# A change to a kernel

A Trainium2 kernel in raw Bass. Each change is traced through the code before it is run; then its result is given, and at the end why.

## The inputs

From the reference program:

~~~python
D_MODEL = 1024
BATCH = 1
SEQ = 256
DEPTH = 1
DEC_BATCH = 8
DEC_SEQ = 4
PAST_LEN = 2048
PAGE_SIZE = 128
HG_HEADS = 8
HG_DK = 128
HG_DV = 128
HG_DIM = HG_HEADS * HG_DK
HG_CHUNK = 32
SSD_EXPAND = 2
SSD_INNER = SSD_EXPAND * D_MODEL
SSD_HEADDIM = 64
SSD_HEADS = SSD_INNER // SSD_HEADDIM
SSD_GROUPS = 4
SSD_HPG = SSD_HEADS // SSD_GROUPS
SSD_STATE = 128
CONV_K = 4
CONV_DIM = SSD_INNER + 2 * SSD_GROUPS * SSD_STATE
SSD_CHUNK = 64
N_EXPERTS = 32
TOP_K = 4
D_FF = D_MODEL
SWIGLU_LIMIT = 7.0
SWIGLU_ALPHA = 1.702
MOE_BLOCK = 128
ALPHA = (2.0 * DEPTH) ** 0.25
BETA = (8.0 * DEPTH) ** -0.25
LN_EPS = 1e-5
RMS_EPS = 1e-6
IN_SPLITS = (HG_DIM, HG_DIM, HG_DIM, HG_DIM, SSD_INNER, CONV_DIM, SSD_HEADS, D_MODEL, D_MODEL)
N_IN = sum(IN_SPLITS)
kernel_name = 'hgrn2_mamba2_moe_deepnorm_step'
~~~

The reference program's inputs, by name, type and shape:

~~~text
x_prompt: float32 [1, 256, 1024]
x_sample: float32 [8, 4, 1024]
state_hgrn: float32 [1, 8, 8, 128, 128]
state_ssm: float32 [1, 8, 32, 64, 128]
state_conv: float32 [1, 8, 3, 3072]
hg_lower_bounds: float32 [1, 1024]
w_in: float32 [1, 1024, 11296]
hg_norm_w: float32 [1, 1024]
hg_proj: float32 [1, 1024, 1024]
conv_w: float32 [1, 4, 3072]
conv_b: float32 [1, 3072]
dt_bias: float32 [1, 32]
a_log: float32 [1, 32]
d_skip: float32 [1, 32]
ssd_norm_w: float32 [1, 2048]
ssd_proj: float32 [1, 2048, 1024]
w_out: float32 [1, 1024, 1024]
ln1_g: float32 [1, 1024]
ln1_b: float32 [1, 1024]
router_w: float32 [1, 1024, 32]
router_b: float32 [1, 32]
w_gu: float32 [1, 32, 1024, 2048]
b_gu: float32 [1, 32, 2048]
w_down: float32 [1, 32, 1024, 1024]
b_down: float32 [1, 32, 1024]
ln2_g: float32 [1, 1024]
ln2_b: float32 [1, 1024]
~~~

## The kernel

This version passes the check below. Parts that the changes do not touch are left out, as marked.

~~~python
# ... lines 1 to 3 stand in the diff
F32 = mybir.dt.float32
BF16 = mybir.dt.bfloat16
I32 = mybir.dt.int32
U32 = mybir.dt.uint32
ALU = mybir.AluOpType
ACT = mybir.ActivationFunctionType
AX_X = mybir.AxisListType.X
P = 128
D = 1024
SEQ = 256
NB, NS = 8, 4
T = SEQ + NB * NS
TILES = ((0, 128), (128, 128), (256, 32))
KD = D // P
# ... lines 18 to 24 left out
CT = XBC // P
XT_ = INNER // P
# ... lines 27 to 33 stand in the diff
LN_EPS, RMS_EPS = 1e-5, 1e-6
C_Q, C_F, C_V, C_G, C_Z = 0, D, 2 * D, 3 * D, 4 * D
# ... lines 36 to 39 left out
CW = 512
# ... lines 41 to 46 left out
class Steps:
# ... lines 48 to 50 left out
        self.eng = eng
        return self
    def __call__(self, ins):
        ins.then_inc(self.sem, 1)
        self.n = self.n + 1
        self.eng.wait_ge(self.sem, self.n)
@contextmanager
def turns(eng, first, end, *counts):
    base = [s.n - first * per for s, per in counts]
    with eng.Fori(first, end) as i:
        for (s, per), b in zip(counts, base):
            s.n = i * per + b
        yield i
    for (s, per), b in zip(counts, base):
        s.n = b + end * per
def build(nc, x_prompt, x_sample, state_hgrn, state_ssm, state_conv, hg_lower_bounds, w_in, hg_norm_w, hg_proj,
# ... lines 67 to 70 left out
    base = (nc.sbuf_base + 31) // 32 * 32
    def at(name, kb, shape, dt=F32):
        return nc.alloc_sbuf_tensor_at(name, shape, dt, offset=base + int(kb * 1024))
    def S(name):
        return ctx.enter_context(nc.semaphore(name))
# ... lines 76 to 81 left out
    with ctx:
        ps = ctx.enter_context(nc.psum_tensor("ps", [P, 8, 512], F32))
        ident = at("ident", 96, [P, P])
        tri = at("tri", 96.5, [P, P])
        ones = at("ones", 97, [P, P])
# ... lines 87 to 94 left out
        prow = at("prow", 100.5, [P, 1])
# ... lines 96 to 148 left out
        dstep, astep, pstep = Steps(S("dve_step")), Steps(S("act_step")), Steps(S("pool_step"))
        stored = 0
        with nc.Block() as block:
# ... lines 152 to 170 left out
            def _(pool):
# ... lines 172 to 187 left out
                for r in range(4):
                    pstep(g.affine_select(out=cmask[32 * r:32 * r + 32, :], in_=ones[32 * r:32 * r + 32, 0:CH],
                                    compare_op=ALU.is_ge, fill=0.0, base=0, pattern=[[1, CH]],
                                    channel_multiplier=-1))
# ... lines 192 to 401 left out
        xres = at("xres", 154, [P, 3, D])
# ... lines 403 to 489 left out
        m_w = [S(f"expert_piece_loaded{i}") for i in range(RING)]
        m_re, m_ok = S("first_experts_reloaded"), S("first_experts_right")
        t_wr, t_b3 = S("router_loaded"), S("expert_bias_parts_ready")
        t_vt, t_gs, t_gb = S("ln_vectors_transposed"), S("router_weights_scaled"), S("router_offsets_ready")
        nc.clear_and_free_semaphores(projecting)
# ... lines 495 to 501 stand in the diff
        t_eb, t_tb, t_tab = S("block_experts_ready"), S("block_table_row"), S("block_table_ready")
        t_e, t_ex, t_y = S("top_values_ready"), S("top_exp_ready"), S("residual_scaled")
        m_f = S("expert_piece_used")
# ... lines 505 to 521 stand in the diff
        onesb = at("onesb", 98.25, [P, P], BF16)
        tri3 = at("tri3", 98.5, [32, 3, 32], BF16)
        id3x = at("id3x", 98.75, [32, 3, 32], BF16)
        j64 = at("j64", 99, [P, 5])
        ix8 = at("ix8", 99.0625, [P, 3, 8], U32)
# ... lines 527 to 535 stand in the diff
        bvec = at("bvec", 100.875, [P, E_])
        wr = at("wr", 101, [P, KD, E_])
# ... lines 538 to 542 left out
        nmu = at("nmu", 103.46875, [P, 3])
        nmr = at("nmr", 103.5, [P, 3])
        lgo = at("lgo", 103.53125, [P, 3, E_])
        lg = at("lg", 97.5, [P, 3, E_])
# ... lines 547 to 555 stand in the diff
        eg = at("eg", 196.5, [P, 3, TOPK, E_])
        bg3 = at("bg3", 199, [96, 2 * D], BF16)
        bd3 = at("bd3", 203, [96, D], BF16)
        id3 = at("id3", 205, [96, E_], BF16)
        lngr = at("lngr", 205.25, [16, P])
        dest = at("dest", 205.125, [P, 3, E_])
        gm = at("gm", 205.5, [P, 3, E_])
        psel = at("psel", 205.875, [P, 3, BLK], BF16)
        tab = at("tab", 206.25, [1, 96], I32)
        TAB_N, TAB_F = 64, 65
        esel = at("esel", 206.625, [96, BLK], BF16)
# ... lines 567 to 612 stand in the diff
            return x[:, :, SEQ:T].rearrange("p h (c s) -> p h c s", s=NS)
        bands = [slice(32 * i, 32 * i + 32) for i in range(4)]
        def group(n):
            return n % 2, n // 2
        with nc.Block() as block:
            @block.sync
            def _(sp):
# ... lines 620 to 670 left out
                def piece(e, i, n, sem):
                    src, dst, r = (w_gu, wgu[n], 256 * i) if i < 4 else (w_down, wdn[n], 512 * (i - 4))
                    rows = 256 if i < 4 else 512
                    sp.dma_start(dst[:], src[0, bass.ds(e, 1), r:r + rows, :].rearrange("a (p k) n -> p (a k) n", p=P)).then_inc(sem, 16)
                sp.wait_ge(s_out, 96)
                for t in range(2):
                    sp.dma_start(xres[:, t, :], x_prompt[0, P * t:P * t + P, :]).then_inc(g_xr, 16)
                sp.dma_start(xres[0:32, 2, :], x_sample.rearrange("b s d -> (b s) d")).then_inc(g_xr, 16)
# ... lines 679 to 681 left out
                for band in bands[0:3]:
                    sp.dma_start(bgs[band, :], b_gu[0]).then_inc(t_b, 16)
# ... lines 684 to 692 left out
                for n in range(2):
                    sp.wait_ge(g_s, 6 + 2 * n)
                    sp.dma_start(ring[n][:], hg_proj[0].rearrange("(k p) n -> p k n", p=P)[:, :, CW * n:CW * n + CW]).then_inc(s_w[n], 16)
                for i in range(2, 4):
                    piece(0, i, i, m_w[i])
                for n in range(2):
                    sp.wait_ge(g_h, 4 + 4 * n)
                    sp.dma_start(ring[n][:], w_out[0].rearrange("(k p) n -> p k n", p=P)[:, :, CW * n:CW * n + CW]).then_inc(s_w[n], 16)
                piece(0, 4, 4, m_w[4])
                sp.wait_ge(g_mx, 5)
                piece(1, 0, 6, m_w[6])
# ... lines 704 to 709 stand in the diff
                    e0, e1 = expert(sp, 0), expert(sp, 1)
                    for i in range(RING):
                        sp.wait_ge(m_w[i], 16)
                        piece(e0 if i < 6 else e1, i % 6, i, m_re)
                    sp.wait_ge(m_re, 16 * RING)
# ... lines 715 to 738 stand in the diff
                        sp.dma_start(y_prompt[0, P * t:P * t + P, CW * h:CW * h + CW], yacc[:, t, CW * h:CW * h + CW]).then_inc(s_out, 16)
                    if t == 0:
                        y_s = y_sample.rearrange("b s d -> (b s) d")
                        for q in range(4):
                            sp.dma_start(y_s[:, 256 * q:256 * q + 256], yq[bands[q], :]).then_inc(s_out, 16)
                sp.wait_ge(s_out, 96 + 16 * 8)
            @block.gpsimd
            def _(pool):
# ... lines 747 to 763 left out
                for b in range(NB):
                    pool.wait_ge(r_tr, 4 * b + 4)
                    g.tensor_tensor(hst[b % 4][:], hst[b % 4][:], dec[:].rearrange("p (i b) -> p i b", b=NB)[:, :, b:b + 1]
                                    .broadcast_to([P, XT_, SN]), ALU.mult).then_inc(r_dc, 1)
# ... lines 768 to 772 left out
                for t in range(2):
                    x = xdt[:, t, :].rearrange("p (h d) -> p h d", d=SP_)
                    g.tensor_tensor(x, x, dtmp[:, t, :].unsqueeze(2).broadcast_to([P, SH, SP_]), ALU.mult).then_inc(r_w, 1)
                pool.wait_ge(h_oi, 1)
                for i in range(2):
                    g.tensor_tensor(vm[i][:], vts[:, i, :].unsqueeze(1).broadcast_to([P, NB, P]),
                                    bs2[:].unsqueeze(2).broadcast_to([P, NB, P]), ALU.mult).then_inc(h_vm, 1)
                for half in range(2):
                    for c in range(2):
                        s = Sb[half][:, :, 4 * c:4 * c + 4, :]
                        g.tensor_tensor(s, s, lst[:, 4 * c:4 * c + 4, 8 + 4 * half:12 + 4 * half].rearrange("p h b -> p b h").unsqueeze(3)
                                        .broadcast_to([P, 4, 4, P]), ALU.mult).then_inc(h_sd, 1)
                pstep(g.tensor_copy(trib[:], tri[:]))
                pstep(g.tensor_copy(onesb[:], ones[:]))
                pstep(g.iota(j64[:], [[BLK, 5]], base=0, channel_multiplier=0, allow_small_or_imprecise_dtypes=True))
                pstep(g.tensor_copy(tri3[:], tri[0:32, 0:32].unsqueeze(1).broadcast_to([32, 3, 32])))
# ... lines 789 to 794 stand in the diff
                    pstep(g.tensor_copy(part3[32:64, :], whole[32:64, :]))
                    pstep(g.tensor_copy(part3[64:96, :], whole[64:96, :]))
                    pstep(g.tensor_tensor(whole[64:96, :], whole[64:96, :], part3[64:96, :], ALU.subtract))
# ... lines 798 to 801 left out
                h2 = xres[0:96, 2, :]
                pool.wait_ge(t_c, 1)
                g.tensor_tensor(hres[0:96, :], h2, hp2[:], ALU.subtract).then_inc(t_r, 1)
# ... lines 805 to 827 stand in the diff
                a = nc.scalar
                astep.on(act)
# ... lines 830 to 853 left out
                a.activation(dabs[:], dabs[:], ACT.Ln, bias=1.0).then_inc(q_dt, 1)
# ... lines 855 to 979 left out
                for h in range(HH):
# ... lines 981 to 983 left out
                    a.activation(onT[:, h, :], ps[:, h % 4, 0:T], ACT.Copy, scale=hgw[:, h:h + 1]).then_inc(h_nc, 1)
                for i in range(I_GB + 5, I_END):
                    evacuate(i)
                def turned(j):
                    t, n, b = TURN[j]
                    t0, rows = TILES[t]
                    act.wait_ge(t_ht, j + 1)
                    a.copy(hTr[:, 4 * n:4 * n + 4, t0:t0 + rows], ps[:, b, 0:4 * rows].rearrange("p (k s) -> p k s", s=rows)).then_inc(t_hc, 1)
# ... lines 992 to 995 left out
                def cast(t, i, n, residual):
                    cols = slice(CW * n, CW * n + CW)
                    act.wait_ge(t_r, residual)
                    a.copy(hp0[t][:, i, cols], hres[:, cols]).then_inc(t_c, 1)
# ... lines 1000 to 1002 left out
                act.wait_ge(t_h, 1)
                a.copy(hp2[:], xres[0:96, 2, :]).then_inc(t_c, 1)
# ... lines 1005 to 1007 left out
                act.wait_ge(t_r, 1)
                for band in bands[1:3]:
                    a.copy(hp2[band, :], hres[band, :]).then_inc(t_c, 1)
                for n in range(2):
                    act.wait_ge(t_h, 2 + n)
                    a.copy(hp0[0][:, 0, CW * n:CW * n + CW], xres[:, 0, CW * n:CW * n + CW]).then_inc(t_c, 1)
                act.wait_ge(t_r, 2)
                a.copy(hp2[64:96, :], hres[64:96, :]).then_inc(t_c, 1)
# ... lines 1016 to 1018 left out
                for q in range(4):
                    last = a.activation(yq[bands[q], :], xres[0:32, 2, 256 * q:256 * q + 256], ACT.Copy, scale=ALPHA)
                last.then_inc(t_y, 1)
                cast(0, 2, 0, 5)
# ... lines 1023 to 1037 stand in the diff
                a.copy(xe[:].rearrange("p f h j -> p (f h j)"), ps[:, B_XT, :]).then_inc(m_xc, 1)
                act.wait_ge(t_e, 1)
                a.activation(gt4[:], gt4[:], ACT.Exp).then_inc(t_ex, 1)
                a.activation(yacc[:, 1, :], xres[:, 1, :], ACT.Copy, scale=ALPHA).then_inc(t_y, 1)
# ... lines 1042 to 1072 stand in the diff
                    a.activation(fvar[:, t:t + 1], fvar[:, t:t + 1], ACT.Sqrt).then_inc(f_q, 1)
            @block.vector
            def _(dve):
                v = nc.vector
                dstep.on(dve)
                v.tensor_tensor(lb4[:, 0, :], lbv, lbv, ALU.subtract).then_inc(h_lb, 1)
# ... lines 1079 to 1084 left out
                for r in range(2):
                    v.tensor_tensor(dtb8[:, r], dta[0:32, 2, :].rearrange("p (i r) -> p r i", r=2)[:, r, :].unsqueeze(2).broadcast_to([32, XT_, NB]),
                                    bsel[:].unsqueeze(1).broadcast_to([32, XT_, NB]), ALU.mult).then_inc(q_dx, 1)
# ... lines 1088 to 1103 left out
                for j in range(12):
# ... lines 1105 to 1107 left out
                    v.tensor_tensor(xdt[0:rows, t, GW * q:GW * q + GW].rearrange("p (h d) -> p h d", d=SP_),
                                    ps[0:rows, q, :].rearrange("p (h d) -> p h d", d=SP_),
                                    dtv[0:rows, t, HPG * q:HPG * q + HPG].unsqueeze(2).broadcast_to([rows, HPG, SP_]), ALU.mult).then_inc(q_xv, 1)
# ... lines 1111 to 1245 left out
                def gated(n):
                    half, t = group(n)
                    cols = slice(512 * half, 512 * half + 512)
# ... lines 1249 to 1328 left out
                def normal(t, cols):
                    rows = TILES[t][1]
                    return v.scalar_tensor_tensor(xres[0:rows, t, cols], xres[0:rows, t, cols], var[0:rows, t:t + 1], lnb[0:rows, cols], ALU.mult, ALU.add)
                def choose(j, t, b):
                    rows = TILES[t][1]
                    dve.wait_ge(t_lg, j + 1)
# ... lines 1335 to 1340 left out
                    v.tensor_reduce(msk[0:rows, t, :], eq[0:rows, t, :, :].rearrange("p k e -> p e k"), AX_X, ALU.max).then_inc(t_mk, 1)
                both = (slice(0, CW), slice(CW, D))
# ... lines 1343 to 1352 left out
                v.tensor_copy(xres[64:96, 2, :], xres[0:32, 2, :]).then_inc(t_h, 1)
# ... lines 1354 to 1358 left out
                for cols in both:
                    normal(0, cols).then_inc(t_h, 1)
                evict(4)
# ... lines 1362 to 1393 stand in the diff
                    dstep(v.tensor_scalar(dsel[:].unsqueeze(2), dest[:, :, bass.ds(e, 1)], boff[:, 0:1], None, ALU.subtract))
                    v.tensor_tensor(psel[:], jcol[:].unsqueeze(1).broadcast_to([P, 3, BLK]), dsel[:].unsqueeze(2).broadcast_to([P, 3, BLK]),
                                    ALU.is_equal).then_inc(m_p, 1)
# ... lines 1397 to 1403 left out
                def run(b, odd, pair):
                    e = expert(dve, b)
                    dve.wait_ge(m_p, b + 1)
                    if not odd:
                        dstep(v.memset(gsel[:, :, 1, :], 0.0))
                    v.tensor_tensor(gsel[:, :, 1 if odd else 0, :], psel[:], gm[:, :, bass.ds(e, 1)].broadcast_to([P, 3, BLK]), ALU.mult).then_inc(m_g, 1)
                    v.tensor_copy(esel[:], id3[:, bass.ds(e, 1)].broadcast_to([96, BLK])).then_inc(m_g, 1)
                    dstep(v.tensor_scalar(boff[:], boff[:], float(BLK), None, ALU.add))
                    dve.wait_ge(m_x, b + 1)
                    dve.wait_ge(m_g, b * 2 + 2)
                    tokens(expert(dve, b + 1))
                    if pair is not None:
# ... lines 1416 to 1432 stand in the diff
                dve.wait_ge(t_ex, 1)
                dstep(v.tensor_reduce(gsum[:], gt4[:], AX_X, ALU.add))
                dstep(v.reciprocal(gsum[:], gsum[:]))
                dstep(v.tensor_tensor(gt4[:], gt4[:], gsum[:].unsqueeze(2).broadcast_to([P, 3, TOPK]), ALU.mult))
                for t, (_, rows) in enumerate(TILES):
                    dstep(v.tensor_tensor(eg[0:rows, t, :, :], eq[0:rows, t, :, :], gt4[0:rows, t, :].unsqueeze(2).broadcast_to([rows, TOPK, E_]), ALU.mult))
# ... lines 1439 to 1446 stand in the diff
                    v.scalar_tensor_tensor(y, y, 1.0, ps[:, b, 0:y.shape[-1]], ALU.mult, ALU.add, accum_out=acc).then_inc(f_a, 1)
                def mean(t):
                    dve.wait_ge(f_a, 2 * t + 3)
                    lstep(v.tensor_tensor(nmu[:, t:t + 1], fsum[:, 2 * t:2 * t + 1], fsum[:, 2 * t + 1:2 * t + 2], ALU.add))
                    v.tensor_scalar(nmu[:, t:t + 1], nmu[:, t:t + 1], -1.0 / D, None, ALU.mult).then_inc(f_c, 1)
                def weigh2(t):
                    return v.scalar_tensor_tensor(yacc[:, t, :], yacc[:, t, :], nmu[:, t:t + 1], lnw2[:], ALU.add, ALU.mult)
                def spread(j, t):
                    dve.wait_ge(f_v, (1, 2, 3)[j])
                    v.tensor_scalar(fvar[:, t:t + 1], fsq[:, t:t + 1], 1.0 / D, LN_EPS, ALU.mult, ALU.add).then_inc(f_r, 1)
# ... lines 1457 to 1459 left out
                def normal2(t):
                    for cols in both:
                        v.scalar_tensor_tensor(yacc[:, t, cols], yacc[:, t, cols], fvar[:, t:t + 1], lnb2[:, cols], ALU.mult, ALU.add).then_inc(f_y, 1)
                final(yq[:], B_S, 0, fsum[:, 4:5])
# ... lines 1464 to 1487 stand in the diff
            @block.tensor
            def _(pe):
# ... lines 1490 to 1821 left out
                def turn(j, evicted):
# ... lines 1823 to 1828 left out
                    last.then_inc(t_ht, 1)
                def logits(t, b, ks, copied):
# ... lines 1831 to 1834 left out
                    if k == KD - 1:
                        last.then_inc(t_lg, 1)
# ... lines 1837 to 1849 left out
                pe.wait_ge(t_hc, 3)
                turn(4, 5)
# ... lines 1852 to 1885 stand in the diff
                        last = m.transpose(ps[:, B_XT, f * P:(f + 1) * P], src[:, f // 2, f % 2, :], ident[:])
                    last.then_inc(m_xt, 1)
                def turn_a():
                    src = av_[:].rearrange("q (p k) -> q k p", k=4)
                    for f in range(4):
                        last = m.transpose(ps[:, B_AT, f * P:(f + 1) * P], src[:, f, :], ident[:])
                    last.then_inc(m_at, 1)
# ... lines 1893 to 1907 left out
                            pe.wait_ge(m_sa, n + (j - 2))
                        (prompt(j, B_S + j % 3) if j < 4 else samples(B_S + j % 3)).then_inc(m_s, 1)
# ... lines 1910 to 1916 stand in the diff
                            scatter(pair * NSC)
                        if i == 4:
                            pe.wait_ge(m_g, b * 2 + 2)
                            for bank, col in ((B_G, 0), (B_U, D)):
                                for h in range(2):
                                    last = m.matmul(ps[half[h], bank, :], esel[:], bg3[:, col + CW * h:col + CW * h + CW], start=False, stop=True)
# ... lines 1923 to 1936 stand in the diff
                            for k in range(2):
                                f, hx = 2 * (i % 2) + k, i // 2
                                for bank, col in ((B_G, 0), (B_U, D)):
                                    for h in range(2):
                                        last = m.matmul(ps[half[h], bank, :], xe[:, f, hx, :],
                                                        wgu[n][:, k, col + CW * h:col + CW * h + CW], start=(i == 0 and k == 0), stop=False)
                        else:
                            for k in range(4):
                                for h in range(2):
                                    last = m.matmul(ps[half[h], B_Y, :], aT[:, k, i - 4, :], wdn[n][:, k, CW * h:CW * h + CW],
                                                    start=(i == 4 and k == 0), stop=False)
                        if i == 5:
# ... lines 1949 to 1965 stand in the diff
                prompt(0, B_S + 1).then_inc(f_s, 1)
                prompt(1, B_S + 2).then_inc(f_s, 1)
                pe.wait_ge(f_k, 1)
                pe.wait_ge(f_a, 1)
                m.matmul(ps[:, B_Y, 0:1], selq[:], fsum[:, 4:5], start=True, stop=True).then_inc(f_m, 1)
                prompt(2, B_G).then_inc(f_s, 1)
                prompt(3, B_U).then_inc(f_s, 1)
                pe.wait_ge(f_v, 2)
                m.matmul(ps[:, B_Y, 1:2], selq[:], fsq[:, 2:3], start=True, stop=True).then_inc(f_m, 1)
# ... lines 1975 to 1994 left out
~~~

## The check

Each version is built for the chip and then run in the instruction-level simulator with its race detector on. The run must end, and the outputs must be finite and agree with the reference within bounds. A version can fail by a data race, a semaphore race, a deadlock, NaN or inf, wrong values, a read of memory that it has not written, or a refusal by the build. The simulator fills memory that was never written with NaN and refuses most reads of bytes that still belong to an earlier tile.

## Change 1, to the kernel above

~~~diff
--- before.py
+++ after.py
@@ -1,3 +1,4 @@
+import math
 from contextlib import ExitStack, contextmanager
 import concourse.bass as bass
 from concourse import mybir
@@ -27,7 +28,7 @@
 CK = 4
 E_, TOPK = 32, 4
 BLK = 64
-RING = 8
+RING = 9
 NBLK = (T * TOPK + E_ * (BLK - 1)) // BLK
 LIMIT, SALPHA = 7.0, 1.702
 ALPHA = 2.0 ** 0.25
@@ -495,7 +496,8 @@
         t_b = S("expert_biases_loaded")
         t_ht, t_hc = S("mix_transposed"), S("mix_transposed_copied")
         ln_r, ln_s, t_h = S("ln_variance_ready"), S("ln_rooted"), S("h_ready")
-        t_c, t_r = S("h_part_cast"), S("h_residual_ready")
+        t_c, t_r, t_q = S("h_part_cast"), S("h_residual_ready"), S("last_h_residual_ready")
+        t_z = S("last_h_part_ready")
         t_k = S("router_constants_ready")
         t_lg, t_mk = S("logits_ready"), S("choices_ready")
         t_c2, t_cm = S("sample_counts_ready"), S("token_counts_ready")
@@ -505,17 +507,18 @@
         m_p, m_g = S("block_tokens_selected"), S("block_gates_selected")
         m_x, m_xs, m_xt, m_xc = S("block_gathered"), S("block_copied"), S("block_transposed"), S("block_transposed_copied")
         m_u = S("gate_up_ready")
-        m_gl, m_sg, m_a = S("gate_limited"), S("gate_sigmoid_ready"), S("activation_ready")
+        m_sg, m_a = S("gate_sigmoid_ready"), S("activation_ready")
         m_at, m_ac = S("activation_transposed"), S("activation_copied")
         m_gt, m_gc = S("pair_gates_transposed"), S("pair_gates_copied")
         m_yc = S("block_output_copied")
         m_s, m_sa = S("scattered"), S("scattered_added")
         f_w, f_k = S("ln2_loaded"), S("sample_sums_selector_ready")
         f_s, f_a, f_m = S("last_pair_scattered"), S("last_pair_added"), S("sample_sums_ready")
+        f_n = S("sample_mean_ready")
         f_c, f_v, f_r, f_q = S("ln2_mean_ready"), S("ln2_squares_ready"), S("ln2_variance_ready"), S("ln2_rooted")
         f_y = S("y_ready")
         lstep = Steps(S("last_dve_step"))
-        buf_kb = (64, 80, 116, 132, 32, 48, 0, 16)
+        buf_kb = (64, 80, 116, 132, 32, 48, 0, 16, 166)
         wgu = [at(f"wGU{i}", kb, [P, 2, 2 * D]) for i, kb in enumerate(buf_kb)]
         wdn = [at(f"wD{i}", kb, [P, 4, D]) for i, kb in enumerate(buf_kb)]
         trib = at("trib", 98, [P, P], BF16)
@@ -527,9 +530,6 @@
         id4 = at("id4", 99.1875, [P, 3, TOPK])
         gt4 = at("gt4", 99.25, [P, 3, TOPK])
         gsum = at("gsum", 99.3125, [P, 3])
-        nbl = at("nbl", 99.5, [P, E_])
-        binc = at("binc", 99.625, [P, E_])
-        bexc = at("bexc", 99.75, [P, E_])
         ebc = at("ebc", 99.875, [P, 1])
         lngT = at("lngT", 100.625, [P, 16])
         gvec = at("gvec", 100.75, [P, E_])
@@ -547,9 +547,9 @@
         mx8 = at("mx8", 97.875, [P, 3, 8])
         hp0 = [at("hp0", 148, [P, 3, D], BF16), at("hp1", 187, [P, 3, D], BF16)]
         hp2 = at("hp2", 193, [96, D], BF16)
-        hres = at("hres", 174, [P, D])
+        hres = at("hres", 183, [P, D])
         yacc = at("yacc", 154, [P, 2, D])
-        hTr = at("hTr", 178, [P, KD, T])
+        hTr = at("hTr", 174, [P, KD, T])
         bgs = at("bgs", 178, [96, 2 * D])
         bds = at("bds", 186, [96, D])
         eq = at("eq", 195, [P, 3, TOPK, E_])
@@ -567,46 +567,49 @@
         dsel = at("dsel", 206.75, [P, 3])
         boff = at("boff", 206.78125, [P, 1])
         msk = at("msk", 206.8125, [P, 3, E_], BF16)
-        cum2 = at("cum2", 207, [96, E_])
         fl2 = at("fl2", 207.125, [1, 2])
         rbr = at("rbr", 207.375, [P, E_])
-        nb5 = at("nb5", 178, [P, E_, 5])
+        nb5 = at("nb5", 198, [P, E_, 5])
+        blocks = at("blocks", 182, [P, 1 + 5 * E_])
+        nidb = at("nidb", 198.6875, [P, P], BF16)
+        jcol1 = at("jcol1", 207.5, [P, BLK])
+        dsl = at("dsl", 195, [P, 3, E_])
         gsel = at("gsel", 163, [P, 3, 2, BLK])
         gT = at("gT", 164.5, [P, T])
-        gl = at("gl", 166, [P, CW])
-        up = at("up", 168, [P, CW])
-        sg = at("sg", 170, [P, CW])
-        av_ = at("act_values", 172, [P, CW])
-        ysb = [at(f"ysb{i}", 174 + 2 * i, [P, CW]) for i in range(2)]
-        xs = at("xs", 178, [P, CW])
-        xe = at("xe", 180, [P, 4, 2, BLK])
-        aT = at("aT", 182, [P, 4, 2, BLK])
-        lnw2 = at("lnw2", 104, [P, D])
-        lnb2 = at("lnb2", 108, [P, D])
-        yq = at("yq", 112, [P, 256])
-        lnw4 = at("lnw4", 113, [P, 256])
-        lnb4 = at("lnb4", 114, [P, 256])
-        selq = at("selq", 115, [P, P])
+        xs = at("xs", 104, [P, CW])
+        xe = at("xe", 106, [P, 4, 2, BLK])
+        aT = at("aT", 108, [P, 4, 2, BLK])
+        up = at("up", 110, [P, CW])
+        sg = at("sg", 112, [P, CW])
+        av_ = at("act_values", 114, [P, CW])
+        ysb = [at(f"ysb{i}", 183 + 2 * i, [P, CW]) for i in range(2)]
+        yq = at("yq", 101, [P, 256])
+        selq = at("selq", 102, [P, P])
+        lnw2 = at("lnw2", 148, [P, D])
+        lnb2 = at("lnb2", 187, [P, D])
+        lnw4 = at("lnw4", 193, [P, 256])
+        lnb4 = at("lnb4", 194, [P, 256])
         fsum = at("fsum", 162, [P, 8])
         fsq = at("fsq", 162.0625, [P, 8])
         fvar = at("fvar", 162.125, [P, 8])
-        lnq = at("lnq", 166, [P, D])
-        junkq = at("junkq", 170, [P, 256])
+        lnq = at("lnq", 104, [P, D])
+        junkq = at("junkq", 108, [P, 256])
         MIX = ((2, 0, 0), (0, 0, 1), (2, 1, 2), (0, 1, 3), (1, 0, 0), (1, 1, 1))
         TURN = ((2, 0, 6), (2, 1, 7), (0, 0, 4), (0, 1, 5), (1, 0, 4), (1, 1, 5))
         NSC = 5
-        TURNS = (NBLK - 1) // 4
+        TURNS = (NBLK - 1) // 6
+        SGMAX = 1.0 / (1.0 + math.exp(-SALPHA * LIMIT))
         B_X, B_XT, B_G, B_U, B_Y, B_S = 0, 1, 2, 3, 4, 5
         B_GT, B_AT = B_S, B_S + 1
         def last_block(eng):
             return eng.value_load(tab[0:1, TAB_N:TAB_N + 1], min_val=0, max_val=NBLK - 1)
         def expert(eng, b):
             return eng.value_load(tab[0:1, bass.ds(b, 1)], min_val=0, max_val=E_ - 1)
-        def four(eng, it, left, body, r=0):
-            with eng.If(it * 4 + r < left):
+        def six(eng, it, left, body, r=0):
+            with eng.If(it * 6 + r < left):
                 body(it, r)
-                if r < 3:
-                    four(eng, it, left, body, r + 1)
+                if r < 5:
+                    six(eng, it, left, body, r + 1)
         def chunks32(x):
             return x[:, :, 0:SEQ].rearrange("p h (c s) -> p h c s", s=CH)
         def chunks4(x):
@@ -704,6 +707,9 @@
                 sp.wait_ge(g_mx, 6)
                 piece(0, 5, 5, m_w[5])
                 piece(1, 1, 7, m_w[7])
+                sp.wait_ge(t_lg, 3)
+                sp.wait_ge(t_h, 5)
+                piece(1, 2, 8, m_w[8])
                 sp.wait_ge(t_tab, 3)
                 wrong = sp.value_load(tab[0:1, TAB_F:TAB_F + 1], min_val=0, max_val=2)
                 with sp.If(wrong > 0):
@@ -715,24 +721,23 @@
                 sp.sem_inc(m_ok, 1)
                 end = last_block(sp)
                 e = expert(sp, 1)
-                for i in range(2, 6):
-                    sp.wait_ge(m_f, i - 1)
-                    piece(e, i, (6 + i) % RING, m_w[(6 + i) % RING])
-                sp.wait_ge(t_h, 5)
-                sp.wait_ge(t_ht, 6)
+                for g in range(RING, 12):
+                    sp.wait_ge(m_f, g - RING + 1)
+                    piece(e, g - 6, g % RING, m_w[g % RING])
+                def reload(it, r):
+                    e = expert(sp, it * 6 + (r + 2))
+                    for i in range(6):
+                        g = 12 + 6 * r + i
+                        sp.wait_ge(m_f, it * 36 + (g - RING + 1))
+                        piece(e, i, g % RING, m_w[g % RING])
+                with sp.Fori(0, TURNS) as it:
+                    six(sp, it, end - 1, reload)
+                sp.wait_ge(m_x, end + 2)
                 sp.dma_start(lnw2[:], row(ln2_g[0])).then_inc(f_w, 16)
                 sp.dma_start(lnb2[:], row(ln2_b[0])).then_inc(f_w, 16)
                 for q in range(4):
                     sp.dma_start(lnw4[bands[q], :], ln2_g[0, 256 * q:256 * q + 256].partition_broadcast(32)).then_inc(f_w, 16)
                     sp.dma_start(lnb4[bands[q], :], ln2_b[0, 256 * q:256 * q + 256].partition_broadcast(32)).then_inc(f_w, 16)
-                def reload(it, r):
-                    e = expert(sp, it * 4 + (r + 2))
-                    for i in range(6):
-                        g = 12 + 6 * r + i
-                        sp.wait_ge(m_f, it * 24 + (g - 7))
-                        piece(e, i, g % RING, m_w[g % RING])
-                with sp.Fori(0, TURNS) as it:
-                    four(sp, it, end - 1, reload)
                 for t in range(2):
                     for h in range(2):
                         sp.wait_ge(f_y, 2 * t + h + 2)
@@ -789,6 +794,9 @@
                 g.tensor_copy(id3x[:], ident[0:32, 0:32].unsqueeze(1).broadcast_to([32, 3, 32])).then_inc(t_k, 1)
                 pool.wait_ge(t_k, 1)
                 pool.wait_ge(t_b, 16 * 6)
+                pstep(g.iota(jcol1[:], [[1, BLK]], base=1, channel_multiplier=0, allow_small_or_imprecise_dtypes=True))
+                pstep(g.tensor_scalar(nidb[:], ident[:], -1.0, None, ALU.mult))
+                pstep(g.tensor_scalar(bgs[:, D:2 * D], bgs[:, D:2 * D], 1.0, None, ALU.add))
                 for whole, part3 in ((bgs, bg3), (bds, bd3)):
                     pstep(g.tensor_copy(part3[:], whole[:]))
                     pstep(g.tensor_tensor(whole[:], whole[:], part3[:], ALU.subtract))
@@ -805,23 +813,16 @@
                 pool.wait_ge(t_c, 3)
                 pool.wait_ge(t_r, 1)
                 g.tensor_tensor(hres[64:96, :], hres[64:96, :], hp2[64:96, :], ALU.subtract).then_inc(t_r, 1)
-                for t in range(2):
+                for i in range(2):
                     for n in range(2):
                         cols = slice(CW * n, CW * n + CW)
-                        pool.wait_ge(t_c, 6 if t == 0 else 11 + n)
-                        pool.wait_ge(t_r, 2 + 4 * t + n)
-                        g.tensor_tensor(hres[:, cols], xres[:, t, cols], hp0[t][:, 0, cols], ALU.subtract).then_inc(t_r, 1)
-                    for n in range(2):
-                        cols = slice(CW * n, CW * n + CW)
-                        pool.wait_ge(t_c, (7 if t == 0 else 13) + n)
-                        pool.wait_ge(t_r, 4 + 4 * t + n)
-                        g.tensor_tensor(hres[:, cols], hres[:, cols], hp0[t][:, 1, cols], ALU.subtract).then_inc(t_r, 1)
-                pool.wait_ge(t_r, 10)
-                pool.wait_ge(t_h, 5)
-                pool.wait_ge(t_ht, 6)
+                        pool.wait_ge(t_c, 6 if i == 0 else 7 + n)
+                        pool.wait_ge(t_r, 2 + 2 * i + n)
+                        g.tensor_tensor(hres[:, cols], hres[:, cols] if i else xres[:, 0, cols], hp0[0][:, i, cols], ALU.subtract).then_inc(t_r, 1)
+                pool.wait_ge(m_x, 1)
                 for band in bands:
                     pstep(g.tensor_scalar(selq[band, :].rearrange("p (q s) -> p q s", s=32), ident[band, band].unsqueeze(1).broadcast_to([32, 4, 32]),
-                                                 1.0 / D, None, ALU.mult))
+                                                 -1.0 / D, None, ALU.mult))
                 g.sem_inc(f_k, 1)
             @block.scalar
             def _(act):
@@ -1023,15 +1024,14 @@
                 cast(0, 2, 1, 6)
                 turned(4)
                 a.activation(yacc[:, 0, :], xres[:, 0, :], ACT.Copy, scale=ALPHA).then_inc(t_y, 1)
+                turned(5)
                 root(2)
-                turned(5)
                 for n in range(2):
                     act.wait_ge(t_h, 4 + n)
                     a.copy(hp0[1][:, 0, CW * n:CW * n + CW], xres[:, 1, CW * n:CW * n + CW]).then_inc(t_c, 1)
-                cast(1, 1, 0, 7)
-                cast(1, 1, 1, 8)
-                cast(1, 2, 0, 9)
-                cast(1, 2, 1, 10)
+                for n in range(2):
+                    act.wait_ge(t_q, 1 + n)
+                    a.copy(hp0[1][:, 1, CW * n:CW * n + CW], ps[:, 4 + n, :]).then_inc(t_c, 1)
                 act.wait_ge(m_x, 1)
                 a.copy(xs[:], ps[:, B_X, :]).then_inc(m_xs, 1)
                 act.wait_ge(m_xt, 1)
@@ -1042,31 +1042,32 @@
                 act.wait_ge(t_tab, 2)
                 end = last_block(act)
                 def run(b, odd):
-                    act.wait_ge(m_gl, b + 1)
-                    a.activation(sg[:], gl[:], ACT.Sigmoid, scale=SALPHA).then_inc(m_sg, 1)
+                    act.wait_ge(m_u, b + 1)
+                    a.activation(sg[:], ps[:, B_G, :], ACT.Sigmoid, scale=SALPHA).then_inc(m_sg, 1)
                     act.wait_ge(m_x, b + 2)
                     a.copy(xs[:], ps[:, B_X, :]).then_inc(m_xs, 1)
                     act.wait_ge(m_gt, b + 1)
                     a.copy(gT[:], ps[:, B_GT, 0:T]).then_inc(m_gc, 1)
-                    act.wait_ge(m_u, b + 1)
+                    act.wait_ge(m_at, b + 1)
+                    a.copy(aT[:].rearrange("p f h j -> p (f h j)"), ps[:, B_AT, :]).then_inc(m_ac, 1)
                     act.wait_ge(m_xt, b + 2)
                     a.copy(xe[:].rearrange("p f h j -> p (f h j)"), ps[:, B_XT, :]).then_inc(m_xc, 1)
-                    act.wait_ge(m_at, b + 1)
-                    a.copy(aT[:].rearrange("p f h j -> p (f h j)"), ps[:, B_AT, :]).then_inc(m_ac, 1)
                     act.wait_ge(m_f, b * 6 + 6)
                     half = slice(BLK, 2 * BLK) if odd else slice(0, BLK)
                     a.copy(ysb[0][half, :], ps[0:BLK, B_Y, :]).then_inc(m_yc, 1)
                 run(0, False)
                 with act.Fori(0, TURNS) as it:
-                    four(act, it, end, lambda it, r: run(it * 4 + (r + 1), r % 2 == 0))
+                    six(act, it, end, lambda it, r: run(it * 6 + (r + 1), r % 2 == 0))
                 a.activation(fvar[:, 7:8], ones[:, 0:1], ACT.Sqrt)
-                for t in range(2):
-                    if t == 1:
-                        act.wait_ge(f_c, 2)
-                        a.activation(junkq[:], yq[:], ACT.Square, accum_out=fsq[:, 2:3]).then_inc(f_v, 1)
-                        act.wait_ge(f_v, 2)
-                    act.wait_ge(f_c, 1 + 2 * t)
-                    a.activation(lnq[:], yacc[:, t, :], ACT.Square, bias=nmu[:, t:t + 1], accum_out=fsq[:, t:t + 1]).then_inc(f_v, 1)
+                act.wait_ge(f_c, 1)
+                a.activation(lnq[:], yacc[:, 0, :], ACT.Square, bias=nmu[:, 0:1], accum_out=fsq[:, 0:1]).then_inc(f_v, 1)
+                act.wait_ge(f_m, 1)
+                a.copy(nmu[:, 2:3], ps[:, B_Y, 0:1]).then_inc(f_n, 1)
+                act.wait_ge(f_n, 1)
+                a.activation(junkq[:], yq[:], ACT.Square, bias=nmu[:, 2:3], accum_out=fsq[:, 2:3]).then_inc(f_v, 1)
+                act.wait_ge(f_v, 2)
+                act.wait_ge(f_c, 2)
+                a.activation(lnq[:], yacc[:, 1, :], ACT.Square, bias=nmu[:, 1:2], accum_out=fsq[:, 1:2]).then_inc(f_v, 1)
                 for j in range(3):
                     act.wait_ge(f_r, j + 1)
                     t = (0, 2, 1)[j]
@@ -1362,32 +1363,39 @@
                 choose(0, 2, 2)
                 choose(1, 0, 3)
                 dve.wait_ge(t_c2, 1)
-                v.tensor_copy(cum2[:], ps[0:96, 6, 0:E_])
-                dstep(v.tensor_copy(msk[0:96, 2, :], ps[0:96, 6, E_:2 * E_]))
+                dstep(v.tensor_copy(msk[0:96, 2, :], ps[0:96, 6, 0:E_]))
                 evict(5)
                 variance(1)
                 for cols in both:
                     dstep(weigh(1, cols))
                 scales(2, 1)
-                normal(1, both[0]).then_inc(t_h, 1)
                 choose(2, 1, 2)
-                normal(1, both[1]).then_inc(t_h, 1)
+                dstep(v.memset(blocks[:, 0:1], 0.0))
+                for cols in both:
+                    normal(1, cols).then_inc(t_h, 1)
                 dve.wait_ge(t_cm, 1)
-                dstep(v.tensor_tensor(nb5[:], ps[:, 7, 64:96].unsqueeze(2).broadcast_to([P, E_, 5]), j64[:].unsqueeze(1).broadcast_to([P, E_, 5]), ALU.is_gt))
-                dstep(v.tensor_reduce(nbl[:], nb5[:], AX_X, ALU.add))
-                dstep(v.tensor_tensor_scan(binc[:], ones[:, 0:E_], nbl[:], 0.0, ALU.mult, ALU.add))
-                dstep(v.tensor_scalar(bexc[:], binc[:], prow[:, 0:1], None, ALU.is_le))
-                v.tensor_reduce(ebc[:], bexc[:], AX_X, ALU.add).then_inc(t_eb, 1)
-                dve.wait_ge(t_eb, 1)
-                dstep(v.tensor_tensor(bexc[:], binc[:], nbl[:], ALU.subtract))
-                v.scalar_tensor_tensor(dest[:, 0:2, :], bexc[:].unsqueeze(1).broadcast_to([P, 2, E_]), float(BLK),
-                                       ps[:, 7, 0:64].rearrange("p (t e) -> p t e", e=E_), ALU.mult, ALU.add)
-                dstep(v.scalar_tensor_tensor(dest[0:96, 2, :], bexc[0:96, :], float(BLK), cum2[:], ALU.mult, ALU.add))
+                dstep(v.tensor_tensor(nb5[:], ps[:, 7, 96:128].unsqueeze(2).broadcast_to([P, E_, 5]), j64[:].unsqueeze(1).broadcast_to([P, E_, 5]), ALU.is_gt))
+                dstep(v.tensor_tensor_scan(blocks[:, 1:1 + 5 * E_], ones[:, 0:1].broadcast_to([P, 5 * E_]), nb5[:].rearrange("p e j -> p (e j)"), 0.0,
+                                           ALU.mult, ALU.add))
+                before = blocks[:, 0:5 * E_].rearrange("p (e j) -> p e j", j=5)[:, :, 0]
+                through = blocks[:, 1:1 + 5 * E_].rearrange("p (e j) -> p e j", j=5)[:, :, 4]
+                dstep(v.scalar_tensor_tensor(dest[:], before.unsqueeze(1).broadcast_to([P, 3, E_]), float(BLK),
+                                             ps[:, 7, 0:96].rearrange("p (t e) -> p t e", e=E_), ALU.mult, ALU.add))
                 dstep(v.tensor_tensor(dest[:], dest[:], msk[:], ALU.mult))
+                dstep(v.scalar_tensor_tensor(dsl[:], dest[:], float(BLK), dest[:], ALU.is_le, ALU.mult))
+                dstep(v.tensor_reduce(dsel[:], dsl[:], AX_X, ALU.add))
+                v.tensor_tensor(psel[:], jcol1[:].unsqueeze(1).broadcast_to([P, 3, BLK]), dsel[:].unsqueeze(2).broadcast_to([P, 3, BLK]),
+                                ALU.is_equal).then_inc(m_p, 1)
+                dstep(v.tensor_scalar(lg[:, 0, :], through, prow[:, 0:1], None, ALU.is_le))
+                v.tensor_reduce(ebc[:], lg[:, 0, :], AX_X, ALU.add).then_inc(t_eb, 1)
+                for n in range(2):
+                    cols = slice(CW * n, CW * n + CW)
+                    dve.wait_ge(t_c, 13 + n)
+                    v.tensor_tensor(hp0[1][:, 2, cols], ps[:, 4 + n, :], hp0[1][:, 1, cols], ALU.subtract).then_inc(t_z, 1)
                 v.memset(boff[:], 1.0)
                 dve.wait_ge(t_tb, 1)
                 v.tensor_scalar(tab[0:1, 0:64], ps[0:1, 3, 0:64], float(E_ - 1), None, ALU.min).then_inc(t_tab, 1)
-                v.tensor_scalar(tab[0:1, TAB_N:TAB_N + 1], binc[0:1, E_ - 1:E_], -1.0, None, ALU.add).then_inc(t_tab, 1)
+                v.tensor_scalar(tab[0:1, TAB_N:TAB_N + 1], blocks[0:1, 5 * E_:5 * E_ + 1], -1.0, None, ALU.add).then_inc(t_tab, 1)
                 dstep(v.tensor_tensor(fl2[:], ps[0:1, 3, 0:2], ecol[0:1, 0:2], ALU.not_equal))
                 v.tensor_tensor(tab[0:1, TAB_F:TAB_F + 1], fl2[:, 0:1], fl2[:, 1:2], ALU.add).then_inc(t_tab, 1)
                 def tokens(e):
@@ -1416,17 +1424,13 @@
                         for j in range(NSC):
                             add(j, pair * NSC)
                     dve.wait_ge(m_u, b + 1)
-                    v.tensor_scalar(gl[:], ps[:, B_G, :], LIMIT, None, ALU.min).then_inc(m_gl, 1)
-                    dstep(v.tensor_scalar(up[:], ps[:, B_U, :], LIMIT, -LIMIT, ALU.min, ALU.max))
-                    dve.wait_ge(m_gl, b + 1)
-                    dstep(v.scalar_tensor_tensor(up[:], up[:], 1.0, gl[:], ALU.add, ALU.mult))
+                    dstep(v.tensor_scalar(up[:], ps[:, B_U, :], LIMIT + 1.0, 1.0 - LIMIT, ALU.min, ALU.max))
                     dve.wait_ge(m_sg, b + 1)
-                    v.tensor_tensor(av_[:], up[:], sg[:], ALU.mult).then_inc(m_a, 1)
+                    dstep(v.scalar_tensor_tensor(up[:], ps[:, B_G, :], LIMIT, up[:], ALU.min, ALU.mult))
+                    v.scalar_tensor_tensor(av_[:], sg[:], SGMAX, up[:], ALU.min, ALU.mult).then_inc(m_a, 1)
                     dve.wait_ge(m_f, b * 6 + 6)
                     half = slice(BLK, 2 * BLK) if odd else slice(0, BLK)
                     v.tensor_copy(ysb[1][half, :], ps[BLK:2 * BLK, B_Y, :]).then_inc(m_yc, 1)
-                dve.wait_ge(t_tab, 1)
-                tokens(expert(dve, 0))
                 dve.wait_ge(t_tab, 2)
                 end = last_block(dve)
                 v.tensor_tensor(gt4[:], mx8[:, :, 0:TOPK], mx8[:, :, 0:1].broadcast_to([P, 3, TOPK]), ALU.subtract).then_inc(t_e, 1)
@@ -1439,8 +1443,8 @@
                     dstep(v.tensor_reduce(gm[0:rows, t, :], eg[0:rows, t, :, :].rearrange("p k e -> p e k"), AX_X, ALU.add))
                 dve.wait_ge(t_y, 3)
                 run(0, False, None)
-                with turns(dve, 0, TURNS, (dstep, 18)) as it:
-                    four(dve, it, end, lambda it, r: run(it * 4 + (r + 1), r % 2 == 0, it * 2 + r // 2 if r % 2 else None))
+                with turns(dve, 0, TURNS, (dstep, 27)) as it:
+                    six(dve, it, end, lambda it, r: run(it * 6 + (r + 1), r % 2 == 0, it * 3 + r // 2 if r % 2 else None))
                 lstep.on(dve)
                 def final(y, b, n, acc):
                     dve.wait_ge(f_s, n + 1)
@@ -1464,24 +1468,21 @@
                 final(yacc[:, 0, 0:CW], B_S + 1, 1, fsum[:, 0:1])
                 final(yacc[:, 0, CW:D], B_S + 2, 2, fsum[:, 1:2])
                 mean(0)
-                dve.wait_ge(f_m, 1)
-                v.tensor_scalar(yq[:], yq[:], ps[:, B_Y, 0:1], None, ALU.subtract).then_inc(f_c, 1)
                 final(yacc[:, 1, 0:CW], B_G, 3, fsum[:, 2:3])
                 final(yacc[:, 1, CW:D], B_U, 4, fsum[:, 3:4])
                 mean(1)
                 dve.wait_ge(f_w, 16 * 10)
-                dve.wait_ge(f_v, 1)
                 spread(0, 0)
+                dve.wait_ge(f_n, 1)
+                lstep(v.scalar_tensor_tensor(yq[:], yq[:], nmu[:, 2:3], lnw4[:], ALU.add, ALU.mult))
                 lstep(weigh2(0))
                 dve.wait_ge(f_m, 2)
-                v.tensor_scalar(fvar[:, 2:3], ps[:, B_Y, 1:2], 1.0, LN_EPS, ALU.mult, ALU.add).then_inc(f_r, 1)
+                v.tensor_scalar(fvar[:, 2:3], ps[:, B_Y, 1:2], -1.0, LN_EPS, ALU.mult, ALU.add).then_inc(f_r, 1)
                 inverse(0, 0)
                 spread(2, 1)
                 inverse(1, 2)
-                lstep(v.scalar_tensor_tensor(yq[:], yq[:], fvar[:, 2:3], lnw4[:], ALU.mult, ALU.mult))
-                v.tensor_tensor(yq[:], yq[:], lnb4[:], ALU.add).then_inc(f_y, 1)
+                v.scalar_tensor_tensor(yq[:], yq[:], fvar[:, 2:3], lnb4[:], ALU.mult, ALU.add).then_inc(f_y, 1)
                 normal2(0)
-                dve.wait_ge(f_v, 3)
                 lstep(weigh2(1))
                 inverse(2, 1)
                 normal2(1)
@@ -1852,34 +1853,39 @@
                 logits(0, 3, range(KD), 4)
                 pe.wait_ge(t_mk, 1)
                 pe.wait_ge(t_k, 1)
-                m.matmul(ps[0:96, 6, 0:E_], tri3[:].rearrange("p r s -> p (r s)"), msk[0:32, 2, :], start=True, stop=False)
-                m.matmul(ps[0:96, 6, E_:2 * E_], id3x[:].rearrange("p r s -> p (r s)"), msk[0:32, 2, :], start=False, stop=True)
-                m.matmul(ps[:, 7, 0:96].rearrange("p (t e) -> p t e", e=E_), onesb[0:32, :], msk[0:32, 2:3, :].broadcast_to([32, 3, E_]),
-                         start=True, stop=False).then_inc(t_c2, 1)
+                m.matmul(ps[0:96, 6, 0:E_], id3x[:].rearrange("p r s -> p (r s)"), msk[0:32, 2, :], start=True, stop=True)
+                for o in (0, 32, 96):
+                    m.matmul(ps[:, 7, o:o + 32], onesb[0:32, :], msk[0:32, 2, :], start=(o == 0), stop=False)
+                m.matmul(ps[0:96, 7, 64:96], tri3[:].rearrange("p r s -> p (r s)"), msk[0:32, 2, :], start=False, stop=False).then_inc(t_c2, 1)
                 mix(5, range(4, KD))
                 logits(1, 2, range(0, 4), 5)
                 pe.wait_ge(t_mk, 2)
                 m.matmul(ps[:, 7, 0:32], trib[:], msk[:, 0, :], start=False, stop=False)
-                m.matmul(ps[:, 7, 32:96].rearrange("p (t e) -> p t e", e=E_), onesb[:], msk[:, 0:1, :].broadcast_to([P, 2, E_]), start=False, stop=False)
+                for o in (32, 96):
+                    m.matmul(ps[:, 7, o:o + 32], onesb[:], msk[:, 0, :], start=False, stop=False)
                 pe.wait_ge(t_hc, 4)
                 turn(5, 6)
                 logits(1, 2, range(4, KD), 6)
                 pe.wait_ge(t_mk, 3)
-                m.matmul(ps[:, 7, 64:96], onesb[:], msk[:, 1, :], start=False, stop=False)
+                m.matmul(ps[:, 7, 96:128], onesb[:], msk[:, 1, :], start=False, stop=False)
                 m.matmul(ps[:, 7, 32:64], trib[:], msk[:, 1, :], start=False, stop=True).then_inc(t_cm, 1)
-                pe.wait_ge(t_eb, 1)
-                m.matmul(ps[0:1, 3, 0:64], ebc[0:64, 0:1], ident[0:64, 0:64], start=True, stop=True).then_inc(t_tb, 1)
+                for n in range(2):
+                    cols = slice(CW * n, CW * n + CW)
+                    pe.wait_ge(t_h, 4 + n)
+                    m.matmul(ps[:, 4 + n, :], ident[:], xres[:, 1, cols], start=True, stop=False)
+                    pe.wait_ge(t_c, 11 + n)
+                    m.matmul(ps[:, 4 + n, :], nidb[:], hp0[1][:, 0, cols], start=False, stop=True).then_inc(t_q, 1)
                 half = [slice(0, BLK), slice(BLK, 2 * BLK)]
-                def gather():
-                    for h in range(2):
-                        cols = slice(CW * h, CW * h + CW)
-                        last = m.matmul(ps[half[h], B_X, :], psel[0:96, 2, :], hp2[:, cols], start=True, stop=False)
-                    for t in range(2):
-                        for i in range(3):
-                            for h in range(2):
-                                cols = slice(CW * h, CW * h + CW)
-                                last = m.matmul(ps[half[h], B_X, :], psel[:, t, :], hp0[t][:, i, cols], start=False, stop=(t == 1 and i == 2))
-                    last.then_inc(m_x, 1)
+                def gather(t):
+                    if t == 2:
+                        for h in range(2):
+                            m.matmul(ps[half[h], B_X, :], psel[0:96, 2, :], hp2[:, CW * h:CW * h + CW], start=True, stop=False)
+                        return
+                    for i in range(3):
+                        for h in range(2):
+                            last = m.matmul(ps[half[h], B_X, :], psel[:, t, :], hp0[t][:, i, CW * h:CW * h + CW], start=False, stop=(t == 1 and i == 2))
+                    if t == 1:
+                        last.then_inc(m_x, 1)
                 def turn_x():
                     src = xs[:].rearrange("q (i p k) -> q i k p", i=2, k=2)
                     for f in range(4):
@@ -1910,7 +1916,7 @@
                 def run(b, turn0, first, pair):
                     pe.wait_ge(m_xc, b + 1)
                     for i in range(6):
-                        n, loaded = (first + i) % RING, turn0 * 48 + 16 * ((first + i) // RING + 1)
+                        n, loaded = (first + i) % RING, turn0 * 64 + 16 * ((first + i) // RING + 1)
                         if i == 1 and pair is not None:
                             pe.wait_ge(m_gc, b)
                             pe.wait_ge(m_yc, b * 2)
@@ -1923,14 +1929,15 @@
                             last.then_inc(m_u, 1)
                             pe.wait_ge(m_p, b + 2)
                             pe.wait_ge(m_xs, b + 1)
-                            gather()
+                            for t in (2, 0, 1):
+                                gather(t)
                             if pair is not None:
                                 pe.wait_ge(m_sa, pair * NSC + NSC)
                             turn_g()
+                            pe.wait_ge(m_a, b + 1)
+                            turn_a()
                             pe.wait_ge(m_xs, b + 2)
                             turn_x()
-                            pe.wait_ge(m_a, b + 1)
-                            turn_a()
                             pe.wait_ge(m_ac, b + 1)
                         pe.wait_ge(m_w[n], loaded)
                         if i < 4:
@@ -1949,17 +1956,20 @@
                             for h in range(2):
                                 last = m.matmul(ps[half[h], B_Y, :], esel[:], bd3[:, CW * h:CW * h + CW], start=False, stop=True)
                         last.then_inc(m_f, 1)
-                pe.wait_ge(t_tab, 2)
-                end = last_block(pe)
                 pe.wait_ge(m_p, 1)
-                pe.wait_ge(t_c, 16)
-                gather()
+                gather(2)
+                gather(0)
+                pe.wait_ge(t_eb, 1)
+                m.matmul(ps[0:1, 3, 0:64], ebc[0:64, 0:1], ident[0:64, 0:64], start=True, stop=True).then_inc(t_tb, 1)
+                pe.wait_ge(t_z, 2)
+                gather(1)
                 pe.wait_ge(m_xs, 1)
                 turn_x()
                 pe.wait_ge(m_ok, 1)
                 run(0, 0, 0, None)
+                end = last_block(pe)
                 with pe.Fori(0, TURNS) as it:
-                    four(pe, it, end, lambda it, r: run(it * 4 + (r + 1), it, 6 + 6 * r, it * 2 + r // 2 if r % 2 else None))
+                    six(pe, it, end, lambda it, r: run(it * 6 + (r + 1), it, 6 + 6 * r, it * 3 + r // 2 if r % 2 else None))
                 pe.wait_ge(m_gc, end + 1)
                 pe.wait_ge(m_yc, end * 2 + 2)
                 samples(B_S).then_inc(f_s, 1)
~~~

### Trace

1. The diff, hunk by hunk.
   - RING goes from 8 to 9. `wgu[8]`/`wdn[8]` sit at 166 KB. Semaphores `t_q`, `t_z`, `f_n` are new, and `m_gl` is gone.
   - SBUF moves: `hres` to 183, `hTr` to 174, `nb5` to 198, `xs`..`av_` to 104–116, `ysb` to 183, `yq` to 101, `selq` to 102, `lnw2`/`lnb2`/`lnw4`/`lnb4` to 148/187/193/194. New: `blocks` 182, `nidb` 198.6875, `jcol1` 207.5, `dsl` 195.
   - Loops go from four to six per turn.
   - SP: piece 8 is added, the reload thresholds change, and the ln2 loads move to the end.
   - Pool: `jcol1`, `nidb`, bias + 1; residual work for tile 1 is removed; `selq` is negated.
   - ACT: sigmoid straight from bank 2, tile-1 parts from banks 4/5, sample mean copied to `nmu[:, 2:3]`.
   - DVE: a scan over `blocks`, first selection through `dsl`, new activation arithmetic, new tail.
   - PE: count columns in bank 7, residual by identity matmuls, split gather, ring arithmetic.

2. Ring. Do the slots come free in time? Piece g reuses the slot of g-9. SP waits `m_f` >= g-8: g=9 waits 1, g=11 waits 3, and `reload` with r=0, i=0 (g=12) waits 4. One turn is 36 pieces, or 4 passes of 9, so 64 per slot: `turn0 * 64`. NBLK = (1152 + 2016) // 64 = 49, so TURNS = 8 and 1 + 48 blocks are covered. The counts agree.

3. Slot 8 occupies 166–182. `hTr` is 8·288·4 = 9216 B, 174–183. `piece(1, 2, 8, ...)` follows `sp.wait_ge(t_lg, 3)`, after all logits, and `t_h` 5, after the last `normal`. `blocks` (644 B from 182) overlaps the tail of `hTr`; its memset follows `choose(2, 1, 2)`, which waits `t_lg` 3. Both are closed by those waits.

4. DVE step count. An even run has memset, `boff`, token subtract and two `up` steps: 5. An odd run has 4. Three pairs make 27, matching `(dstep, 27)`.

5. Could moving `choose(2, 1, 2)` before the normals deadlock? It needs logits, hence `turned(5)` on ACT, which now precedes `root(2)`; `scales(2, 1)` then gets its root. No cycle appears. PE sends `t_q` after `t_c` 11/12, ACT answers with 13/14, DVE with `t_z`, then `gather(1)`. That chain ends.

6. Are `jcol1` and `nidb` ready? Pool writes them before its `t_r` increments. ACT's `cast(0, 2, 1, 6)` precedes `turned(4)`, which feeds the last logits and `t_lg` 3 before DVE reads `jcol1`. PE's `nidb` use waits `t_c` 11. Ordered.

7. Activation. The bias gives u+1, clamped to [-6, 8]. min(sigmoid, SGMAX) equals the sigmoid of the limited gate, and min(g, 7) multiplies it. DVE reads bank 2 after `m_sg`, so not beside ACT; PE reaches `m_a` before any later write there. Values and order hold.

8. `dest[:]` now reads `ps[:, 7, 0:96]` on all partitions, though columns 64:96 are newly written only on 0:96. Rows 96–127 keep what TURN (2,1,7) left over 128 columns. The Trainium skill's PSUM page says `first_mm` clears bits and not data, so finite bytes remain. They are multiplied by `msk`, whose rows there are set in lines left out.

9. `dsl` at 195 is 384 B. `eq` at 195 is [P,3,4,32] F32, 1536 B. Does `eq` still live? `dsl` is written before the block table. Afterwards `eg[0:rows, t, :, :] = eq[0:rows, t, :, :] * gt4` reads `eq`, and no rewrite stands in the printed lines between. So `eq[:, 0, 0:3, :]` holds `dsl` values (mostly 0, otherwise positions 1..64) and the gates `gm[:, 0, :]` of the first 128 prompt tokens are wrong: three of four choices are mostly dropped. Everything is on DVE with `dstep` between, so this is wrong data without a race.

10. The tail. ACT: `a.copy(nmu[:, 2:3], ps[:, B_Y, 0:1]).then_inc(f_n, 1)`, `act.wait_ge(f_n, 1)`, then `a.activation(junkq[:], yq[:], ACT.Square, ...).then_inc(f_v, 1)`, the second `f_v`. DVE: `spread(0, 0)` waits `f_v` 1 only, then `dve.wait_ge(f_n, 1)`, then `scalar_tensor_tensor(yq[:], yq[:], nmu[:, 2:3], lnw4[:], ...)` writing `yq` in place. Does anything hold this write until the Square has read `yq`?
   - `f_v` 1 is the Square over `yacc[:, 0, :]`, issued before the copy. It says nothing about the `yq` Square.
   - `f_n` comes from the copy, and the same increment releases both engines. The Square and the DVE write can then access 101–102 KB together.
   - `f_w` comes from SP's loads. `f_m` 2, which does follow `f_v` 2 through PE, is waited only after the write.
   
   So an ACT read and a DVE write of the same 1 KB are unordered. The Trainium skill's architecture overview says engines run independently and meet only through semaphores. The old code weighted `yq` after `inverse(1, 2)`, which followed the squares; that order is lost. This one stays open.

11. Remaining tail. `selq` is -1/D, so bank 4 column 1 holds -var and the factor -1.0 restores it. `lnw2` at 148 and `lnb2` at 187 replace the `hp0` parts after `m_x` end+2, the last gather: 1 + (end+1). `lnq` over `xs`/`xe` comes after the last PE reads. `yq` shares 101–102 with `wr`; whether logits read `wr` or a scaled copy is left out.

12. Ranking. The overlap of `dsl` and `eq` corrupts gates on every schedule but shows only when outputs are compared. The `yq` race is reached in every run before outputs are compared, and the race detector reports the missing order during the run. The forecast is a data race on `yq` between ACT's Square and DVE's weighting, with wrong values as the second candidate.

Verdict before the run: it fails with a data race (chance of passing: 3 in 100).

### Result

The version read memory that it had not written, or went out of bounds.

~~~text
RuntimeError: Attempt to read data for sbuf tensor eq_1017 (id: 172) accessed memory that's potentially conflicting with
  - dsl_1037 (line 74, 
~~~

## Trying a fix

Step 9 found it: the refused read is of `eq_1017`, id 172; `dsl_1037`, line 74, is the later tile on its bytes. `dsl` needs dead bytes: `nb5` at 198 is consumed by the scan. Step 10's `yq` race needs `f_v` 2 before the DVE write.

~~~diff
--- before.py
+++ after.py
@@ -574,5 +574,5 @@
         nidb = at("nidb", 198.6875, [P, P], BF16)
         jcol1 = at("jcol1", 207.5, [P, BLK])
-        dsl = at("dsl", 195, [P, 3, E_])
+        dsl = at("dsl", 198, [P, 3, E_])
         gsel = at("gsel", 163, [P, 3, 2, BLK])
         gT = at("gT", 164.5, [P, T])
@@ -1475,4 +1475,5 @@
                 spread(0, 0)
                 dve.wait_ge(f_n, 1)
+                dve.wait_ge(f_v, 2)
                 lstep(v.scalar_tensor_tensor(yq[:], yq[:], nmu[:, 2:3], lnw4[:], ALU.add, ALU.mult))
                 lstep(weigh2(0))
~~~

`dsl` takes 384 of the 640 bytes of `nb5`, whose last read precedes it on DVE behind `dstep`; `eg` ends at 198 and `nidb` starts at 198.6875. `f_v` 2 orders ACT's Square of `yq` before DVE's overwrite, and ACT needs nothing from DVE after that wait, so no deadlock. No step count changes. Left-out lines and the six-block loops, not yet reached, remain the risk. Chance of passing: 82 in 100.

The patched version passed the check.

The run confirms that both edits together pass; it was not run on a chip. It does not prove the `yq` hunk, which no run tested alone. The placement cures the gate fault. The kept `f_n` wait is redundant beside `f_v` 2. "ACT needs nothing from DVE after that wait" holds only up to the Square: its later Sqrt turns need `f_r`.

## Why change 1 failed

Scratch placed by address must lie on bytes whose old contents have had their last read. The check states a refusal for bytes of an earlier tile; the run shows it also where the intruder is newer. Before the change, the printed lines put no tile over `eq` between the choices and the gate loop.

A chip would be harmed (not run): by the code, the first 128 prompt tokens get gates from block positions and zeros in place of three choice masks.

The trace in hindsight. Step 9 found the cause, but step 12 then went wrong: it assumed that the overlap "shows only when outputs are compared". One address shared by two names, with the old name read after the new one is written, should have pointed to a refused read.

Step 12 also ranked by detector instead of time. The gate loop stands before `run(0, False, None)`, while the `yq` weighting of step 10 comes after every block. The fault that is certain and earlier had to rank first.

Step 10's race is sound on the printed lines, though no run showed it. The patched version closes it: `dve.wait_ge(f_v, 2)` now precedes the write, and the second `f_v` increment is attached to that Square.

To carry over. When a new scratch tile is placed by address over an existing one, look for a read of the old tile on the shared bytes after the scratch write, with no rewrite of the old tile there in between; in this simulator most such reads are refused on the spot, before any comparison of outputs.
